# A change to a kernel

A Trainium2 kernel in raw Bass for eight cores. Each change is traced through the code before it is run; then its result is given, and at the end why.

## The inputs

From the reference program:

~~~python
D_MODEL = 1024
BATCH = 8
SEQ = 2048
DEPTH = 1
DEC_BATCH = 128
DEC_SEQ = 4
PAST_LEN = 16384
D_MIX = D_MODEL
D_CONV = D_MIX // 2
D_POOL = D_MIX - D_CONV
POOL_WINDOWS = (2, 4, 8, 16)
N_POOL_GROUPS = len(POOL_WINDOWS)
POOL_GC = D_POOL // N_POOL_GROUPS
POOL_MAX = max(POOL_WINDOWS)
CONV_W = 3
D_IN = 4 * D_CONV + 2 * D_POOL
EPS = 1e-6
def setup_inputs(seed: int = 0) -> dict:
    key = jax.random.key(seed)
    ks = jax.random.split(key, 12)
    f32 = jnp.float32
    x_prompt = jax.random.normal(ks[0], (BATCH, SEQ, D_MODEL), f32)
    x_sample = jax.random.normal(ks[1], (DEC_BATCH, DEC_SEQ, D_MODEL), f32)
    state_conv = jax.random.normal(ks[2], (DEPTH, DEC_BATCH, CONV_W - 1, D_CONV), f32)
    state_pool = jax.random.normal(ks[3], (DEPTH, DEC_BATCH, POOL_MAX - 1, D_POOL), f32)
    norm_g = 1.0 + 0.02 * jax.random.normal(ks[4], (DEPTH, D_MODEL), f32)
    w_in = jax.random.normal(ks[5], (DEPTH, D_MODEL, D_IN), f32) * D_MODEL ** -0.5
    conv_w = jax.random.normal(ks[6], (DEPTH, CONV_W, D_CONV), f32) * CONV_W ** -0.5
    pool_w = jax.random.normal(ks[7], (DEPTH, N_POOL_GROUPS, POOL_GC, POOL_GC), f32) * POOL_GC ** -0.5
    pool_scale = 1.0 + 0.02 * jax.random.normal(ks[8], (DEPTH, D_POOL), f32)
    w_out = jax.random.normal(ks[9], (DEPTH, D_MIX, D_MODEL), f32) * D_MIX ** -0.5
    final_g = 1.0 + 0.02 * jax.random.normal(ks[10], (D_MODEL,), f32)
    return {"x_prompt": x_prompt, "x_sample": x_sample,
            "state_conv": state_conv, "state_pool": state_pool,
            "norm_g": norm_g, "w_in": w_in, "conv_w": conv_w, "pool_w": pool_w,
            "pool_scale": pool_scale, "w_out": w_out, "final_g": final_g}
~~~

## The kernel

This version passes the check below. Parts that the changes do not touch are left out, as marked.

~~~python
import contextlib
import numpy as np
import concourse.bass as bass
import concourse.mybir as mybir
from concourse.bass_utils import run_bass_kernel_spmd
F32 = mybir.dt.float32
BF16 = mybir.dt.bfloat16
AF = mybir.ActivationFunctionType
ALU = mybir.AluOpType
N_CORES = 8
D = 1024
NKC = 8
SEQ = 2048
NS = 16
TPOS = 4
EPS = 1e-6
COL_B, COL_C, COL_U, COL_ZA, COL_V, COL_ZB = 0, 512, 1024, 1536, 2048, 2560
COLS = {"b": COL_B, "c": COL_C, "u": COL_U, "za": COL_ZA, "v": COL_V, "zb": COL_ZB}
WINDOWS = (2, 4, 8, 16)
GS_DOWN = (3, 2, 1, 0)
S = 4
NXS = 8
NH = 3
W_PIECES = [[(COL_V + 128 * g, 128)] for g in GS_DOWN] + [[(COL_ZB, 512)]] + [
    [(COL_U + 128 * j, 128), (COL_C + 128 * j, 128), (COL_ZA + 128 * j, 128), (COL_B + 128 * j, 128)]
    for j in range(4)]
def _w_in_layout():
    off = 0
    table = {}
    rng = []
    for k, subs in enumerate(W_PIECES):
        p0 = off
        for (c0, n) in subs:
            for c in range(c0, c0 + n, 128):
                table[c] = (k, off + (c - c0), n)
            off += NKC * n
        rng.append((p0, off))
    return table, rng, off
W_TABLE, W_RNG, W_TOT = _w_in_layout()
class Count:
    def __init__(self, sem, keys):
        self.sem = sem
        self.keys = list(keys)
        self.number = {k: i + 1 for i, k in enumerate(self.keys)}
        self.raised = 0
    def n(self, key):
        return self.number[key]
    def up(self, key):
        assert self.keys[self.raised] == key, (self.keys[self.raised], key)
        self.raised += 1
        return self.sem
class Steps:
    def __init__(self, sem):
        self.sem = sem
        self.n = 0
    def up(self):
        self.n += 1
        return self.sem
class Engine:
    def __init__(self, e):
        self.e = e
        self.seen = {}
    def wait_ge(self, sem, value):
        if self.seen.get(sem.name, 0) < value:
            self.seen[sem.name] = value
            self.e.wait_ge(sem, value)
def build_program():
    nc = bass.Bass("TRN2", target_bir_lowering=False)
    def din(name, shape):
        return nc.dram_tensor(name, list(shape), F32, kind="ExternalInput")
    def dout(name, shape):
        return nc.dram_tensor(name, list(shape), F32, kind="ExternalOutput")
    xp = din("xp", [SEQ, D]).ap()
    xs_d = din("xs", [NS * TPOS, D]).ap()
    sc_d = din("sc", [128, 4, 2 * NS]).ap()
    sp_d = din("sp", [128, 4, 15 * NS]).ap()
    ng_d = din("ng", [128, D]).ap()
    win_d = din("w_in", [128, W_TOT]).ap()
    cw_d = din("cw", [128, 12]).ap()
    pw_d = din("pw", [4, 128, 128]).ap().rearrange("g c d -> c g d")
    psc_d = din("psc", [128, 4]).ap()
    wout_d = din("w_out", [128, NKC * D]).ap()
    fg_d = din("fg", [128, D]).ap()
    yp = dout("yp", [SEQ, D]).ap()
    ys_d = dout("ys", [NS * TPOS, D]).ap()
    ncp_d = dout("ncp", [128, 4, 2]).ap()
# ... lines 87 to 89 left out
    with contextlib.ExitStack() as es:
        def sb(name, shape, dt=F32):
            return es.enter_context(nc.sbuf_tensor(name, list(shape), dt))
        def ps(name, shape, dt=F32):
            return es.enter_context(nc.psum_tensor(name, list(shape), dt))
        def sem(name):
            return es.enter_context(nc.semaphore(name))
        w_in = sb("w_in_bf", [128, W_TOT], BF16)
        w_out = sb("w_out_bf", [128, 2, NKC, 512], BF16)
        pw = sb("pw_bf", [128, 4, 128], BF16)
        gb = sb("gb", [128, D])
        fgb = sb("fgb", [128, D])
        cw = sb("cw_sb", [128, 12])
        psc = sb("psc_sb", [128, 4])
        ident_bf = sb("ident_bf", [128, 128], BF16)
        invcnt = sb("invcnt", [128, 16])
        neghalf = sb("neghalf", [128, 1])
        tmpfix = sb("tmpfix", [128, 16])
        xt = [sb(f"xt{i}", [128, D]) for i in range(NXS)]
        xt_s = sb("xt_s", [128, D])
        xsb = [sb(f"xsb{i}", [128, D], BF16) for i in range(2)]
        hT = [sb(f"hT{i}", [128, NKC, 512], BF16) for i in range(2)]
        hT_s = sb("hT_s", [128, NKC, 64], BF16)
        NSUB = 17
        ssx = sb("ssx", [128, NSUB])
        rx = sb("rx", [128, NSUB])
# ... lines 116 to 134 left out
        pT = ps("pT", [128, 1024], BF16)
        pP = [ps(f"pP{i}", [128, 512]) for i in range(4)]
        pW = ps("pW", [128, 512])
        pO = [ps("pO0", [128, 512]), ps("pO1", [128, 512])]
        pT3 = pT[:].rearrange("p (k t) -> p k t", k=NKC)
        pO0b3 = pO[0].bitcast(BF16)[:].rearrange("p (k t) -> p k t", k=NKC)
        def rows(gs):
            return 64 if gs == 16 else 128
        def xtile(gs):
            return xt_s if gs == 16 else xt[gs % NXS]
        def ntok(b):
            return 64 if b == S else 512
        def unit(b):
            return 16 if b == S else 1
        def hT_of(b):
            return hT_s if b == S else hT[b % 2]
        def mix_of(b):
            return mix_s if b == S else mix
        def pooled_of(b, g):
            return pooledS[g] if b == S else pooled[g]
        def cu(b, j, lo, hi):
            return cu_ext_s[:, j, lo:hi] if b == S else cu_ext[:, j, lo:hi]
        def vx(b, g, lo, hi):
            return v_ext_s[:, g, lo:hi] if b == S else v_ext[:, g, lo:hi]
        def v_new(b, g):
            return vx(b, g, 15 * unit(b), 15 * unit(b) + ntok(b))
        def cu_new(b, j):
            return cu(b, j, 2 * unit(b), 2 * unit(b) + ntok(b))
        def sbz_of(b, g):
            return sbz_s[:, g, :] if b == S else sbz[g][:, :]
        def sa_of(b, j):
            return sa_s[:, :] if b == S else sa[j % 2][:, :]
        def A_of(b, j):
            return Ab_s[:, :] if b == S else Ab[j % 2][:, :]
        GROUP = {0: (0, S), 1: (1,), 2: (2,), 3: (3,)}
        CHUNKS = []
# ... lines 171 to 175 left out
        PLACE = {c: i for i, c in enumerate(CHUNKS)}
        SUBS = [0, 1, 2, 3, 16] + list(range(4, 16))
        OUTS = [0, 1, 16, 2, 3] + list(range(4, 16))
        BG = [(x, g) for b in range(4) for x in GROUP[b] for g in GS_DOWN]
        BJ = [(x, j) for b in range(4) for j in range(4) for x in GROUP[b]]
        PB = [(b, g) for b in range(4) for g in GS_DOWN]
        PJ = [(b, j) for b in range(4) for j in range(4)]
        SQ = ["warm"] + [("x", gs) for gs in SUBS[:5]] + [("x", gs) for gs in range(4, 8)]
        SQ += [("h", gs) for gs in OUTS[:5]]
        SQ += [("x", gs) for gs in range(8, 12)] + [("h", gs) for gs in range(4, 8)]
        SQ += [("x", gs) for gs in range(12, 16)] + [("h", gs) for gs in range(8, 16)]
        pe_tr = Count(sem("pe_tr"), SUBS)
        pe_ch = Count(sem("pe_ch"), CHUNKS)
        pe_pw = Count(sem("pe_pw"), PB[:4] + [(S, "all")] + PB[4:])
        pe_out = Count(sem("pe_out"), [(gs, h) for gs in OUTS for h in range(2)])
        a_sq = Count(sem("a_sq"), SQ)
        a_ev = Count(sem("a_ev"), [gs for gs in SUBS if gs not in (1, 3)])
        a_ch = Count(sem("a_ch"), [c for c in CHUNKS if c[1] in ("v", "zb", "u", "za")])
        a_t1 = Count(sem("a_t1"), BJ)
        d_init = Count(sem("d_init"), ["halo"])
        d_xs = Count(sem("d_xs"), [0, 1, 2, 3, 16] + list(range(8, 16)))
        d_ev = Count(sem("d_ev"), [1, 3])
        d_ch = Count(sem("d_ch"), [c for c in CHUNKS if c[1] in ("c", "b")])
        d_pl = Count(sem("d_pl"), BG)
        d_vr = Count(sem("d_vr"), PB[:12])
# ... lines 201 to 203 left out
        d_th = Count(sem("d_th"), [(gs, h) for gs in OUTS for h in range(2)])
        d_ty = Count(sem("d_ty"), OUTS)
        d_own = Steps(sem("d_own"))
        p_id = Count(sem("p_id"), ["neghalf", "bf"])
        p_rx = Count(sem("p_rx"), SUBS)
        p_xs = Count(sem("p_xs"), range(4, 8))
        p_sum = Count(sem("p_sum"), BG)
# ... lines 211 to 214 left out
        m_g = sem("m_g")
        m_const = sem("m_const")
# ... lines 217 to 220 left out
        m_w = [sem(f"m_w{k}") for k in range(len(W_PIECES))]
        m_wo = [sem(f"m_wo{h}") for h in range(2)]
        m_y = [sem(f"m_y{i}") for i in range(NH)]
        def evac(chunk):
            return a_ch if chunk[1] in ("v", "zb", "u", "za") else d_ch
        def x_landed(gs):
            return (m_xs, 16) if gs == 16 else (m_x[gs % NXS], 16 * (gs // NXS + 1))
        def hslot(gs):
            return OUTS.index(gs) % NH
        def stores_of_slot(gs):
            return OUTS.index(gs) // NH
        block = es.enter_context(nc.Block())
        @block.tensor
        def _(t):
            pe = Engine(t)
            def transposes(gs, q, alt=False):
                m = rows(gs)
                bank = pO0b3 if alt else pT3
                if gs in (4, 5, 6, 7):
                    pe.wait_ge(p_xs.sem, p_xs.n(gs))
                else:
                    pe.wait_ge(d_xs.sem, d_xs.n(gs))
                pe.wait_ge(p_id.sem, p_id.n("bf"))
                if alt and gs == 3:
                    pe.wait_ge(d_ev.sem, d_ev.n(1))
                if not alt and a_ev.n(gs) > 1:
                    pe.wait_ge(a_ev.sem, a_ev.n(gs) - 1)
                for kc in range(NKC):
                    ins = t.transpose(out=bank[:, kc, 0:m], in_=xsb[q][0:m, kc * 128:(kc + 1) * 128],
                                      identity=ident_bf[0:m, 0:m])
                ins.then_inc(pe_tr.up(gs), 1)
            def project(b, kind, i):
                c = (b, kind, i)
                place = PLACE[c]
                n = ntok(b)
                bank = pP[place % 4]
                if place >= 4:
                    was = CHUNKS[place - 4]
                    pe.wait_ge(evac(was).sem, evac(was).n(was))
                piece, off, width = W_TABLE[COLS[kind] + 128 * i]
                pe.wait_ge(m_w[piece], 16)
                if kind == "v":
                    for gs in ([16] if b == S else range(4 * b, 4 * b + 4)):
                        if gs in (1, 3):
                            pe.wait_ge(d_ev.sem, d_ev.n(gs))
                        else:
                            pe.wait_ge(a_ev.sem, a_ev.n(gs))
                for kc in range(NKC):
                    ins = t.matmul(bank[:, 0:n], lhsT=w_in[:, off + kc * width:off + kc * width + 128],
                                   rhs=hT_of(b)[:, kc, 0:n], start=(kc == 0), stop=(kc == NKC - 1))
                ins.then_inc(pe_ch.up(c), 1)
            def pool_map(b, g):
                pe.wait_ge(d_pl.sem, d_pl.n((b, g)))
                pe.wait_ge(m_pw, 16)
                if (b, g) != (0, 3):
                    before = (S, 0) if (b, g) == (1, 3) else PB[PB.index((b, g)) - 1]
                    pe.wait_ge(d_yb.sem, d_yb.n(before))
                t.matmul(pW[:, :], lhsT=pw[:, g, :], rhs=pooled[g][:, :], start=True,
                         stop=True).then_inc(pe_pw.up((b, g)), 1)
            def pool_map_sample():
                pe.wait_ge(d_pl.sem, d_pl.n((S, 0)))
                pe.wait_ge(d_yb.sem, d_yb.n((0, 0)))
                for g in GS_DOWN:
                    ins = t.matmul(pW[:, g * 64:(g + 1) * 64], lhsT=pw[:, g, :], rhs=pooledS[g][:, :], start=True,
                                   stop=True)
                ins.then_inc(pe_pw.up((S, "all")), 1)
            def project_out(b, gs, first=False):
# ... lines 288 to 294 left out
                for h, i in seq:
                    kc = order[i]
                    if kc >= 4:
                        pe.wait_ge(d_yb.sem, d_yb.n((b, kc - 4)))
                    else:
                        pe.wait_ge(d_ya.sem, d_ya.n((b, kc)))
                    if i == 0:
                        pe.wait_ge(m_wo[h], 16)
                        if gs == 0:
                            pe.wait_ge(d_ev.sem, d_ev.n(3))
                        else:
                            was = OUTS[OUTS.index(gs) - 1]
                            pe.wait_ge(d_th.sem, d_th.n((was, h)))
                    ins = t.matmul(pO[h][0:m, :], lhsT=mix_of(b)[:, kc, c0:c0 + m], rhs=w_out[:, h, kc, :],
                                   start=(i == 0), stop=(i == 7))
                    if i == 7:
                        ins.then_inc(pe_out.up((gs, h)), 1)
            for gs in range(4):
                transposes(gs, gs % 2, alt=(gs % 2 == 1))
            for g in GS_DOWN:
                project(0, "v", g)
                if g == 3:
# ... lines 317 to 352 left out
        def _(t):
            act = Engine(t)
            def square(kind, gs):
                m = rows(gs)
                if kind == "x":
                    act.wait_ge(*x_landed(gs))
                else:
                    act.wait_ge(d_th.sem, d_th.n((gs, 1)))
                act.wait_ge(a_sq.sem, a_sq.n((kind, gs)) - 1)
                src = xtile(gs) if kind == "x" else hsb[hslot(gs)]
                dst = ssx if kind == "x" else ssh
                t.activation(out=junk[0:m, :], in_=src[0:m, :], func=AF.Square,
                             accum_out=dst[0:m, gs:gs + 1]).then_inc(a_sq.up((kind, gs)), 1)
            def evacuate(gs):
                m = rows(gs)
                act.wait_ge(pe_tr.sem, pe_tr.n(gs))
                c0 = 0 if gs == 16 else (gs % 4) * 128
                dst = hT_of(S if gs == 16 else gs // 4)
                t.activation(out=dst[:, :, c0:c0 + m], in_=pT3[:, :, 0:m],
                             func=AF.Copy).then_inc(a_ev.up(gs), 1)
            def bank_of(c):
                return pP[PLACE[c] % 4][:, 0:ntok(c[0])]
            def take_v(b, g):
                c = (b, "v", g)
                act.wait_ge(pe_ch.sem, pe_ch.n(c))
                if b == 0:
                    act.wait_ge(d_init.sem, d_init.n("halo"))
                elif b != S:
                    act.wait_ge(d_vr.sem, d_vr.n((b - 1, g)))
                t.activation(out=v_new(b, g), in_=bank_of(c), func=AF.Copy).then_inc(a_ch.up(c), 1)
            def take_zb(b, g):
                c = (b, "zb", g)
                act.wait_ge(pe_ch.sem, pe_ch.n(c))
                if b not in (0, S):
                    act.wait_ge(d_yb.sem, d_yb.n((b - 1, g)))
                t.activation(out=sbz_of(b, g), in_=bank_of(c), func=AF.Silu).then_inc(a_ch.up(c), 1)
            def take_u(b, j):
                c = (b, "u", j)
                act.wait_ge(pe_ch.sem, pe_ch.n(c))
                if b == 0:
                    act.wait_ge(d_init.sem, d_init.n("halo"))
                elif b != S:
                    act.wait_ge(d_cr.sem, d_cr.n((b - 1, j)))
                t.activation(out=cu_new(b, j), in_=bank_of(c), func=AF.Copy).then_inc(a_ch.up(c), 1)
            def sa_A_free(b, j):
                if b == S:
                    return (S, j - 1) if j > 0 else None
                if j >= 2:
                    return (b, j - 2)
                return (b - 1, j + 2) if b > 0 else None
            def take_za(b, j):
                c = (b, "za", j)
                act.wait_ge(pe_ch.sem, pe_ch.n(c))
                if sa_A_free(b, j):
                    act.wait_ge(d_ya.sem, d_ya.n(sa_A_free(b, j)))
                t.activation(out=sa_of(b, j), in_=bank_of(c), func=AF.Silu).then_inc(a_ch.up(c), 1)
            def first_tap(b, j):
                act.wait_ge(d_ch.sem, d_ch.n((b, "c", j)))
                act.wait_ge(m_const, 48)
                if b == S:
                    act.wait_ge(m_sc, 16)
                if sa_A_free(b, j):
                    act.wait_ge(d_ya.sem, d_ya.n(sa_A_free(b, j)))
                t.activation(out=A_of(b, j), in_=cu(b, j, 0, ntok(b)), func=AF.Copy,
                             scale=cw[:, 3 * j:3 * j + 1]).then_inc(a_t1.up((b, j)), 1)
            act.wait_ge(p_id.sem, p_id.n("neghalf"))
            t.activation(out=junk[:, 0:1], in_=neghalf[:, 0:1], func=AF.Silu).then_inc(a_sq.up("warm"), 1)
            for gs in SUBS[:5]:
                square("x", gs)
            evacuate(0)
            evacuate(2)
            for g in GS_DOWN:
                take_v(0, g)
                if g == 3:
# ... lines 427 to 466 left out
        def _(t):
            dve = Engine(t)
            def normalise(gs, q):
                m = rows(gs)
                dve.wait_ge(p_rx.sem, p_rx.n(gs))
                dve.wait_ge(m_g, 16)
                if gs in (2, 3):
                    dve.wait_ge(pe_tr.sem, pe_tr.n(gs - 2))
                elif gs == 16:
                    dve.wait_ge(pe_tr.sem, pe_tr.n(2))
                elif gs >= 8:
                    dve.wait_ge(pe_tr.sem, pe_tr.n(gs - 2))
                t.scalar_tensor_tensor(out=xsb[q][0:m, :], in0=xtile(gs)[0:m, :], scalar=rx[0:m, gs:gs + 1],
                                       in1=gb[0:m, :], op0=ALU.mult, op1=ALU.mult).then_inc(d_xs.up(gs), 1)
            def evacuate(gs):
                dve.wait_ge(pe_tr.sem, pe_tr.n(gs))
                t.tensor_copy(out=hT[0][:, :, gs * 128:(gs + 1) * 128],
                              in_=pO0b3[:, :, :]).then_inc(d_ev.up(gs), 1)
            def pool_diff(b, g):
                w = WINDOWS[g]
                u = unit(b)
                dve.wait_ge(p_sum.sem, p_sum.n((b, g)))
                first = t.scalar_tensor_tensor(
                    out=pooled_of(b, g)[:, :], in0=wsb[w][:, 15 * u:15 * u + ntok(b)], scalar=1.0 / w,
                    in1=v_new(b, g), op0=ALU.mult, op1=ALU.subtract)
                if b != 0:
                    first.then_inc(d_pl.up((b, g)), 1)
                else:
                    first.then_inc(d_own.up(), 1)
                    dve.wait_ge(d_own.sem, d_own.n)
                    n = w - 1
                    t.tensor_tensor(out=tmpfix[:, 0:n], in0=wsb[w][:, 15:15 + n], in1=invcnt[:, 0:n],
                                    op=ALU.mult).then_inc(d_own.up(), 1)
                    dve.wait_ge(d_own.sem, d_own.n)
                    t.tensor_tensor(out=pooled[g][:, 0:n], in0=tmpfix[:, 0:n], in1=v_ext[:, g, 15:15 + n],
                                    op=ALU.subtract).then_inc(d_pl.up((b, g)), 1)
                if b < 3:
                    dve.wait_ge(d_pl.sem, d_pl.n((b, g)))
                    t.tensor_copy(out=v_ext[:, g, 0:15], in_=v_ext[:, g, 512:527]).then_inc(d_vr.up((b, g)), 1)
            def pool_out(b, g, bank, key):
                dve.wait_ge(pe_pw.sem, pe_pw.n(key))
                dve.wait_ge(a_ch.sem, a_ch.n((b, "zb", g)))
                dve.wait_ge(m_const, 48)
                t.scalar_tensor_tensor(out=mix_of(b)[:, 4 + g, :], in0=bank, scalar=psc[:, g:g + 1],
                                       in1=sbz_of(b, g), op0=ALU.mult, op1=ALU.mult).then_inc(d_yb.up((b, g)), 1)
            def bank_of(c):
                return pP[PLACE[c] % 4][:, 0:ntok(c[0])]
            def times_c(b, j):
                c = (b, "c", j)
                dve.wait_ge(pe_ch.sem, pe_ch.n(c))
                dve.wait_ge(a_ch.sem, a_ch.n((b, "u", j)))
                t.tensor_tensor(out=cu_new(b, j), in0=bank_of(c), in1=cu_new(b, j),
                                op=ALU.mult).then_inc(d_ch.up(c), 1)
            def conv(b, j):
                c = (b, "b", j)
                u = unit(b)
                n = ntok(b)
                A = A_of(b, j)
                dve.wait_ge(pe_ch.sem, pe_ch.n(c))
                dve.wait_ge(a_ch.sem, a_ch.n((b, "za", j)))
                t.tensor_tensor(out=sa_of(b, j), in0=bank_of(c), in1=sa_of(b, j),
                                op=ALU.mult).then_inc(d_ch.up(c), 1)
# ... lines 529 to 542 left out
            def residual(gs):
                m = rows(gs)
                k = hslot(gs)
                for h in range(2):
                    dve.wait_ge(pe_out.sem, pe_out.n((gs, h)))
                    if gs == 16:
                        dve.wait_ge(p_xs.sem, p_xs.n(7))
                    elif stores_of_slot(gs):
                        dve.wait_ge(m_y[k], 16 * stores_of_slot(gs))
                    t.tensor_tensor(out=hsb[k][0:m, h * 512:(h + 1) * 512], in0=pO[h][0:m, :],
                                    in1=xtile(gs)[0:m, h * 512:(h + 1) * 512],
                                    op=ALU.add).then_inc(d_th.up((gs, h)), 1)
            def out_norm(gs):
                m = rows(gs)
                k = hslot(gs)
                dve.wait_ge(p_rh.sem, p_rh.n(gs))
                dve.wait_ge(a_sq.sem, a_sq.n(("h", gs)))
                t.scalar_tensor_tensor(out=hsb[k][0:m, :], in0=hsb[k][0:m, :], scalar=rh[0:m, gs:gs + 1],
                                       in1=fgb[0:m, :], op0=ALU.mult, op1=ALU.mult).then_inc(d_ty.up(gs), 1)
            t.memset(v_ext[:, :, 0:15], 0.0)
            t.memset(cu_ext[:, :, 0:2], 0.0)
            for i in range(16):
                ins = t.memset(invcnt[:, i:i + 1], 1.0 / (i + 1))
            ins.then_inc(d_init.up("halo"), 1)
            normalise(0, 0)
            normalise(1, 1)
            evacuate(1)
            normalise(2, 0)
            normalise(3, 1)
            evacuate(3)
            normalise(16, 0)
            for g in GS_DOWN:
                pool_diff(0, g)
# ... lines 576 to 615 left out
        def _(t):
            pool = Engine(t)
            def w_piece(k):
                lo, hi = W_RNG[k]
                t.dma_start(out=w_in[:, lo:hi], in_=win_d[:, lo:hi]).then_inc(m_w[k], 16)
            def w_out_half(h):
                t.dma_start(out=w_out[:, h, :, :].rearrange("p k c -> p (k c)"),
                            in_=wout_d[:, h * NKC * 512:(h + 1) * NKC * 512]).then_inc(m_wo[h], 16)
            def rstd(kind, gs):
                m = rows(gs)
                src, dst, done = (ssx, rx, p_rx) if kind == "x" else (ssh, rh, p_rh)
                pool.wait_ge(a_sq.sem, a_sq.n((kind, gs)))
                t.tensor_scalar(out=dst[0:m, gs:gs + 1], in0=src[0:m, gs:gs + 1], scalar1=1.0 / D, scalar2=EPS,
                                op0=ALU.mult, op1=ALU.add).then_inc(p_own.up(), 1)
                pool.wait_ge(p_own.sem, p_own.n)
                t.tensor_tensor(out=dst[0:m, gs:gs + 1], in0=dst[0:m, gs:gs + 1], in1=neghalf[0:m, :],
                                op=ALU.pow).then_inc(done.up(gs), 1)
            def normalise(gs, q):
                for h in range(2):
                    cs = slice(h * 512, (h + 1) * 512)
                    pool.wait_ge(p_rx.sem, p_rx.n(gs))
                    t.tensor_scalar(out=hsb[2][:, cs], in0=xtile(gs)[:, cs], scalar1=rx[:, gs:gs + 1], scalar2=1.0,
                                    op0=ALU.mult, op1=ALU.mult).then_inc(p_own.up(), 1)
                    pool.wait_ge(p_own.sem, p_own.n)
                    pool.wait_ge(m_g, 16)
                    pool.wait_ge(pe_tr.sem, pe_tr.n(16 if gs == 4 else 3 if gs == 5 else gs - 2))
                    ins = t.tensor_tensor(out=xsb[q][:, cs], in0=hsb[2][:, cs], in1=gb[:, cs], op=ALU.mult)
                    ins.then_inc(p_xs.up(gs) if h == 1 else p_own.up(), 1)
            def window_sums(b, g):
                w = WINDOWS[g]
                u = unit(b)
                need = {w: 15}
                ww = w
                while ww > 2:
                    need[ww // 2] = need[ww] - ww // 2
                    ww //= 2
                hi = 15 * u + ntok(b)
                pool.wait_ge(a_ch.sem, a_ch.n((b, "v", g)))
                if b == S:
                    pool.wait_ge(m_sp, 16)
                for ww in sorted(need):
                    lo = need[ww] * u
                    sh = ww // 2
                    last = BG.index((b, g))
                    used = [k for k in BG[:last] if WINDOWS[k[1]] == ww]
                    if used:
                        pool.wait_ge(d_pl.sem, d_pl.n(used[-1]))
                    if p_own.n:
                        pool.wait_ge(p_own.sem, p_own.n)
                    if last:
                        pool.wait_ge(p_sum.sem, last)
                    if ww == 2:
                        in0, in1 = vx(b, g, lo, hi), vx(b, g, lo - u, hi - u)
                    else:
                        in0, in1 = wsb[sh][:, lo:hi], wsb[sh][:, lo - sh * u:hi - sh * u]
                    ins = t.tensor_tensor(out=wsb[ww][:, lo:hi], in0=in0, in1=in1, op=ALU.add)
                    ins.then_inc(p_sum.up((b, g)) if ww == w else p_own.up(), 1)
            t.memset(ident_bf[:], 0.0).then_inc(p_own.up(), 1)
            t.memset(neghalf[:], -0.5).then_inc(p_id.up("neghalf"), 1)
            pool.wait_ge(p_own.sem, p_own.n)
            t.affine_select(out=ident_bf[:], in_=ident_bf[:], compare_op=ALU.not_equal, fill=1.0, base=0,
                            pattern=[[-1, 128]], channel_multiplier=1).then_inc(p_id.up("bf"), 1)
            pool.wait_ge(p_id.sem, p_id.n("neghalf"))
            rstd("x", 0)
            rstd("x", 1)
            pool.wait_ge(*x_landed(2))
            w_piece(0)
            rstd("x", 2)
            rstd("x", 3)
            for k in range(1, 4):
                w_piece(k)
            t.dma_start(out=pw[:], in_=pw_d).then_inc(m_pw, 16)
            rstd("x", 16)
            w_piece(4)
            w_piece(5)
            for g in GS_DOWN:
                window_sums(0, g)
                if g > 0:
                    w_piece(9 - g)
            w_out_half(0)
            w_out_half(1)
            for g in GS_DOWN:
# ... lines 698 to 719 left out
        def _(t):
            sp = Engine(t)
            def load_x(gs):
                if gs == 16:
                    t.dma_start(out=xt_s[0:64, :], in_=xs_d[:, :]).then_inc(m_xs, 16)
                    return
                if gs >= NXS:
                    sp.wait_ge(d_th.sem, d_th.n((gs - NXS, 1)))
                t.dma_start(out=xt[gs % NXS][:, :], in_=xp[gs * 128:(gs + 1) * 128, :]).then_inc(m_x[gs % NXS], 16)
            def store_y(gs):
                m = rows(gs)
                k = hslot(gs)
                sp.wait_ge(d_ty.sem, d_ty.n(gs))
                dst = ys_d[:, :] if gs == 16 else yp[gs * 128:(gs + 1) * 128, :]
                t.dma_start(out=dst, in_=hsb[k][0:m, :]).then_inc(m_y[k], 16)
            load_x(0)
            t.dma_start(out=gb[:], in_=ng_d).then_inc(m_g, 16)
            for gs in (1, 2, 3, 16):
                load_x(gs)
            t.dma_start(out=cw[:], in_=cw_d).then_inc(m_const, 16)
            t.dma_start(out=psc[:], in_=psc_d).then_inc(m_const, 16)
            t.dma_start(out=v_ext_s[:, :, 0:240], in_=sp_d).then_inc(m_sp, 16)
            t.dma_start(out=cu_ext_s[:, :, 0:32], in_=sc_d).then_inc(m_sc, 16)
            t.dma_start(out=fgb[:], in_=fg_d).then_inc(m_const, 16)
            sp.wait_ge(m_w[4], 16)
            load_x(4)
            load_x(5)
            sp.wait_ge(m_w[5], 16)
            load_x(6)
            load_x(7)
            for gs in OUTS[:5]:
                store_y(gs)
                if gs + NXS < 16:
                    load_x(gs + NXS)
            sp.wait_ge(a_ch.sem, a_ch.n((S, "v", 0)))
            sp.wait_ge(m_sp, 16)
            t.dma_start(out=nps_d, in_=v_ext_s[:, :, 64:304]).then_inc(m_stout, 16)
            sp.wait_ge(d_ch.sem, d_ch.n((S, "c", 3)))
            t.dma_start(out=ncs_d, in_=cu_ext_s[:, :, 64:96]).then_inc(m_stout, 16)
            for gs in OUTS[5:13]:
                store_y(gs)
                if gs + NXS < 16:
                    load_x(gs + NXS)
            sp.wait_ge(a_ch.sem, a_ch.n((3, "v", 0)))
            t.dma_start(out=npp_d, in_=v_ext[:, :, 512:527]).then_inc(m_stout, 16)
            sp.wait_ge(d_ch.sem, d_ch.n((3, "c", 3)))
            t.dma_start(out=ncp_d, in_=cu_ext[:, :, 512:514]).then_inc(m_stout, 16)
            for gs in OUTS[13:]:
                store_y(gs)
            sp.wait_ge(m_stout, 16 * 4)
            for k in range(NH):
                sp.wait_ge(m_y[k], 16 * len([gs for gs in OUTS if hslot(gs) == k]))
            t.nop()
    return nc
_NC_CACHE = {}
def _piece_major(w, pieces):
    outs = []
    for subs in pieces:
        for (c0, n) in subs:
            outs.append(w[:, c0:c0 + n].reshape(NKC, 128, n).transpose(1, 0, 2).reshape(128, NKC * n))
    return np.ascontiguousarray(np.concatenate(outs, axis=1))
def kernel(x_prompt, x_sample, state_conv, state_pool, norm_g, w_in, conv_w, pool_w, pool_scale, w_out, final_g):
    f = np.float32
    x_prompt = np.asarray(x_prompt, f); x_sample = np.asarray(x_sample, f)
    state_conv = np.asarray(state_conv, f); state_pool = np.asarray(state_pool, f)
    w_in2 = _piece_major(np.asarray(w_in, f)[0], W_PIECES)
    w_out2 = _piece_major(np.asarray(w_out, f)[0], [[(0, 512)], [(512, 512)]])
    ng = np.ascontiguousarray(np.broadcast_to(np.asarray(norm_g, f)[0].reshape(1, D), (128, D)))
    fg = np.ascontiguousarray(np.broadcast_to(np.asarray(final_g, f).reshape(1, D), (128, D)))
    cw = np.ascontiguousarray(np.asarray(conv_w, f)[0].T.reshape(4, 128, 3).transpose(1, 0, 2).reshape(128, 12))
    psc = np.ascontiguousarray(np.asarray(pool_scale, f)[0].reshape(4, 128).T)
    pw = np.ascontiguousarray(np.asarray(pool_w, f)[0])
# ... lines 792 to 795 left out
    for c in range(N_CORES):
        sl = slice(NS * c, NS * (c + 1))
        in_maps.append({
            "xp": np.ascontiguousarray(x_prompt[c]),
            "xs": np.ascontiguousarray(x_sample[sl].transpose(1, 0, 2).reshape(NS * TPOS, D)),
            "sc": np.ascontiguousarray(state_conv[0, sl].reshape(NS, 2, 4, 128).transpose(3, 2, 1, 0).reshape(128, 4, 2 * NS)),
            "sp": np.ascontiguousarray(state_pool[0, sl].reshape(NS, 15, 4, 128).transpose(3, 2, 1, 0).reshape(128, 4, 15 * NS)),
            "ng": ng, "w_in": w_in2, "cw": cw, "pw": pw, "psc": psc, "w_out": w_out2, "fg": fg,
        })
    res = run_bass_kernel_spmd(nc, in_maps, core_ids=list(range(N_CORES)))
    R = res.results
# ... lines 807 to 817 left out
~~~

## The check

Each version is built for the chip and then run in the instruction-level simulator with its race detector on. The run must end, and the outputs must be finite and agree with the reference within bounds. A version can fail by a data race, a semaphore race, a deadlock, NaN or inf, wrong values, a read of memory that it has not written, or a refusal by the build. The simulator fills memory that was never written with NaN and refuses most reads of bytes that still belong to an earlier tile.

## Change 1, to the kernel above

~~~diff
--- before.py
+++ after.py
@@ -74,13 +74,12 @@
     xs_d = din("xs", [NS * TPOS, D]).ap()
     sc_d = din("sc", [128, 4, 2 * NS]).ap()
     sp_d = din("sp", [128, 4, 15 * NS]).ap()
-    ng_d = din("ng", [128, D]).ap()
+    gains_d = din("gains", [1, 2 * D]).ap()
     win_d = din("w_in", [128, W_TOT]).ap()
     cw_d = din("cw", [128, 12]).ap()
     pw_d = din("pw", [4, 128, 128]).ap().rearrange("g c d -> c g d")
     psc_d = din("psc", [128, 4]).ap()
     wout_d = din("w_out", [128, NKC * D]).ap()
-    fg_d = din("fg", [128, D]).ap()
     yp = dout("yp", [SEQ, D]).ap()
     ys_d = dout("ys", [NS * TPOS, D]).ap()
     ncp_d = dout("ncp", [128, 4, 2]).ap()
@@ -104,6 +103,7 @@
         ident_bf = sb("ident_bf", [128, 128], BF16)
         invcnt = sb("invcnt", [128, 16])
         neghalf = sb("neghalf", [128, 1])
+        ones = sb("ones_row", [1, 128])
         tmpfix = sb("tmpfix", [128, 16])
         xt = [sb(f"xt{i}", [128, D]) for i in range(NXS)]
         xt_s = sb("xt_s", [128, D])
@@ -176,6 +176,7 @@
         PLACE = {c: i for i, c in enumerate(CHUNKS)}
         SUBS = [0, 1, 2, 3, 16] + list(range(4, 16))
         OUTS = [0, 1, 16, 2, 3] + list(range(4, 16))
+        HALVES = [(gs, h) for gs in range(4) for h in range(2)] + [16] + list(range(4, 16))
         BG = [(x, g) for b in range(4) for x in GROUP[b] for g in GS_DOWN]
         BJ = [(x, j) for b in range(4) for j in range(4) for x in GROUP[b]]
         PB = [(b, g) for b in range(4) for g in GS_DOWN]
@@ -184,17 +185,20 @@
         SQ += [("h", gs) for gs in OUTS[:5]]
         SQ += [("x", gs) for gs in range(8, 12)] + [("h", gs) for gs in range(4, 8)]
         SQ += [("x", gs) for gs in range(12, 16)] + [("h", gs) for gs in range(8, 16)]
-        pe_tr = Count(sem("pe_tr"), SUBS)
+        pe_g = Count(sem("pe_g"), range(4))
+        pe_tr = Count(sem("pe_tr"), HALVES)
         pe_ch = Count(sem("pe_ch"), CHUNKS)
         pe_pw = Count(sem("pe_pw"), PB[:4] + [(S, "all")] + PB[4:])
         pe_out = Count(sem("pe_out"), [(gs, h) for gs in OUTS for h in range(2)])
         a_sq = Count(sem("a_sq"), SQ)
-        a_ev = Count(sem("a_ev"), [gs for gs in SUBS if gs not in (1, 3)])
+        a_g = Count(sem("a_g"), [2, 3])
+        a_ev = Count(sem("a_ev"), SUBS)
         a_ch = Count(sem("a_ch"), [c for c in CHUNKS if c[1] in ("v", "zb", "u", "za")])
         a_t1 = Count(sem("a_t1"), BJ)
         d_init = Count(sem("d_init"), ["halo"])
-        d_xs = Count(sem("d_xs"), [0, 1, 2, 3, 16] + list(range(8, 16)))
-        d_ev = Count(sem("d_ev"), [1, 3])
+        d_g = Count(sem("d_g"), [0, 1])
+        d_xs = Count(sem("d_xs"), [k for k in HALVES if k not in range(4, 8)])
+        d_ev = Count(sem("d_ev"), range(4))
         d_ch = Count(sem("d_ch"), [c for c in CHUNKS if c[1] in ("c", "b")])
         d_pl = Count(sem("d_pl"), BG)
         d_vr = Count(sem("d_vr"), PB[:12])
@@ -204,7 +208,7 @@
         d_th = Count(sem("d_th"), [(gs, h) for gs in OUTS for h in range(2)])
         d_ty = Count(sem("d_ty"), OUTS)
         d_own = Steps(sem("d_own"))
-        p_id = Count(sem("p_id"), ["neghalf", "bf"])
+        p_id = Count(sem("p_id"), ["neghalf", "ones", "bf"])
         p_rx = Count(sem("p_rx"), SUBS)
         p_xs = Count(sem("p_xs"), range(4, 8))
         p_sum = Count(sem("p_sum"), BG)
@@ -233,20 +237,35 @@
         @block.tensor
         def _(t):
             pe = Engine(t)
-            def transposes(gs, q, alt=False):
+            def spread_gains():
+                pe.wait_ge(m_g, 32)
+                pe.wait_ge(p_id.sem, p_id.n("ones"))
+                for i in range(4):
+                    t.matmul(pP[i][:, :], lhsT=ones[:, :], rhs=xt[4 + i // 2][0:1, (i % 2) * 512:(i % 2 + 1) * 512], start=True,
+                             stop=True).then_inc(pe_g.up(i), 1)
+            def first_transposes(gs):
+                bank = pO0b3 if gs % 2 else pT3
+                pe.wait_ge(p_id.sem, p_id.n("bf"))
+                if gs >= 2:
+                    pe.wait_ge(a_ev.sem, a_ev.n(gs - 2))
+                    pe.wait_ge(d_ev.sem, d_ev.n(gs - 2))
+                for h in range(2):
+                    pe.wait_ge(d_xs.sem, d_xs.n((gs, h)))
+                    for kc in range(4 * h, 4 * h + 4):
+                        ins = t.transpose(out=bank[:, kc, :], in_=xsb[gs % 2][:, kc * 128:(kc + 1) * 128],
+                                          identity=ident_bf[:, :])
+                    ins.then_inc(pe_tr.up((gs, h)), 1)
+            def transposes(gs, q):
                 m = rows(gs)
-                bank = pO0b3 if alt else pT3
                 if gs in (4, 5, 6, 7):
                     pe.wait_ge(p_xs.sem, p_xs.n(gs))
                 else:
                     pe.wait_ge(d_xs.sem, d_xs.n(gs))
-                pe.wait_ge(p_id.sem, p_id.n("bf"))
-                if alt and gs == 3:
-                    pe.wait_ge(d_ev.sem, d_ev.n(1))
-                if not alt and a_ev.n(gs) > 1:
-                    pe.wait_ge(a_ev.sem, a_ev.n(gs) - 1)
+                if gs == 16:
+                    pe.wait_ge(d_ev.sem, d_ev.n(2))
+                pe.wait_ge(a_ev.sem, a_ev.n(gs) - 1)
                 for kc in range(NKC):
-                    ins = t.transpose(out=bank[:, kc, 0:m], in_=xsb[q][0:m, kc * 128:(kc + 1) * 128],
+                    ins = t.transpose(out=pT3[:, kc, 0:m], in_=xsb[q][0:m, kc * 128:(kc + 1) * 128],
                                       identity=ident_bf[0:m, 0:m])
                 ins.then_inc(pe_tr.up(gs), 1)
             def project(b, kind, i):
@@ -257,14 +276,16 @@
                 if place >= 4:
                     was = CHUNKS[place - 4]
                     pe.wait_ge(evac(was).sem, evac(was).n(was))
+                else:
+                    pe.wait_ge(d_g.sem, d_g.n(1))
+                    pe.wait_ge(a_g.sem, a_g.n(3))
                 piece, off, width = W_TABLE[COLS[kind] + 128 * i]
                 pe.wait_ge(m_w[piece], 16)
                 if kind == "v":
                     for gs in ([16] if b == S else range(4 * b, 4 * b + 4)):
-                        if gs in (1, 3):
+                        pe.wait_ge(a_ev.sem, a_ev.n(gs))
+                        if gs < 4:
                             pe.wait_ge(d_ev.sem, d_ev.n(gs))
-                        else:
-                            pe.wait_ge(a_ev.sem, a_ev.n(gs))
                 for kc in range(NKC):
                     ins = t.matmul(bank[:, 0:n], lhsT=w_in[:, off + kc * width:off + kc * width + 128],
                                    rhs=hT_of(b)[:, kc, 0:n], start=(kc == 0), stop=(kc == NKC - 1))
@@ -301,6 +322,7 @@
                     if i == 0:
                         pe.wait_ge(m_wo[h], 16)
                         if gs == 0:
+                            pe.wait_ge(a_ev.sem, a_ev.n(3))
                             pe.wait_ge(d_ev.sem, d_ev.n(3))
                         else:
                             was = OUTS[OUTS.index(gs) - 1]
@@ -309,8 +331,9 @@
                                    start=(i == 0), stop=(i == 7))
                     if i == 7:
                         ins.then_inc(pe_out.up((gs, h)), 1)
+            spread_gains()
             for gs in range(4):
-                transposes(gs, gs % 2, alt=(gs % 2 == 1))
+                first_transposes(gs)
             for g in GS_DOWN:
                 project(0, "v", g)
                 if g == 3:
@@ -363,6 +386,10 @@
                 dst = ssx if kind == "x" else ssh
                 t.activation(out=junk[0:m, :], in_=src[0:m, :], func=AF.Square,
                              accum_out=dst[0:m, gs:gs + 1]).then_inc(a_sq.up((kind, gs)), 1)
+            def first_evacuate(gs):
+                act.wait_ge(pe_tr.sem, pe_tr.n((gs, 0)))
+                t.activation(out=hT[0][:, 0:4, gs * 128:(gs + 1) * 128], in_=(pO0b3 if gs % 2 else pT3)[:, 0:4, :],
+                             func=AF.Copy).then_inc(a_ev.up(gs), 1)
             def evacuate(gs):
                 m = rows(gs)
                 act.wait_ge(pe_tr.sem, pe_tr.n(gs))
@@ -408,7 +435,7 @@
                 t.activation(out=sa_of(b, j), in_=bank_of(c), func=AF.Silu).then_inc(a_ch.up(c), 1)
             def first_tap(b, j):
                 act.wait_ge(d_ch.sem, d_ch.n((b, "c", j)))
-                act.wait_ge(m_const, 48)
+                act.wait_ge(m_const, 32)
                 if b == S:
                     act.wait_ge(m_sc, 16)
                 if sa_A_free(b, j):
@@ -417,10 +444,19 @@
                              scale=cw[:, 3 * j:3 * j + 1]).then_inc(a_t1.up((b, j)), 1)
             act.wait_ge(p_id.sem, p_id.n("neghalf"))
             t.activation(out=junk[:, 0:1], in_=neghalf[:, 0:1], func=AF.Silu).then_inc(a_sq.up("warm"), 1)
-            for gs in SUBS[:5]:
-                square("x", gs)
-            evacuate(0)
-            evacuate(2)
+            for i in (2, 3):
+                act.wait_ge(pe_g.sem, pe_g.n(i))
+                t.activation(out=fgb[:, (i - 2) * 512:(i - 1) * 512], in_=pP[i][:, :],
+                             func=AF.Copy).then_inc(a_g.up(i), 1)
+            square("x", 0)
+            square("x", 1)
+            first_evacuate(0)
+            square("x", 2)
+            first_evacuate(1)
+            square("x", 3)
+            first_evacuate(2)
+            first_evacuate(3)
+            square("x", 16)
             for g in GS_DOWN:
                 take_v(0, g)
                 if g == 3:
@@ -469,19 +505,26 @@
             def normalise(gs, q):
                 m = rows(gs)
                 dve.wait_ge(p_rx.sem, p_rx.n(gs))
-                dve.wait_ge(m_g, 16)
-                if gs in (2, 3):
-                    dve.wait_ge(pe_tr.sem, pe_tr.n(gs - 2))
-                elif gs == 16:
-                    dve.wait_ge(pe_tr.sem, pe_tr.n(2))
+                if gs == 16:
+                    dve.wait_ge(pe_tr.sem, pe_tr.n((2, 1)))
                 elif gs >= 8:
                     dve.wait_ge(pe_tr.sem, pe_tr.n(gs - 2))
                 t.scalar_tensor_tensor(out=xsb[q][0:m, :], in0=xtile(gs)[0:m, :], scalar=rx[0:m, gs:gs + 1],
                                        in1=gb[0:m, :], op0=ALU.mult, op1=ALU.mult).then_inc(d_xs.up(gs), 1)
-            def evacuate(gs):
-                dve.wait_ge(pe_tr.sem, pe_tr.n(gs))
-                t.tensor_copy(out=hT[0][:, :, gs * 128:(gs + 1) * 128],
-                              in_=pO0b3[:, :, :]).then_inc(d_ev.up(gs), 1)
+            def first_normalise(gs):
+                dve.wait_ge(p_rx.sem, p_rx.n(gs))
+                dve.wait_ge(d_g.sem, d_g.n(1))
+                if gs >= 2:
+                    dve.wait_ge(pe_tr.sem, pe_tr.n((gs - 2, 1)))
+                for h in range(2):
+                    cs = slice(h * 512, (h + 1) * 512)
+                    t.scalar_tensor_tensor(out=xsb[gs % 2][:, cs], in0=xt[gs][:, cs], scalar=rx[:, gs:gs + 1],
+                                           in1=gb[:, cs], op0=ALU.mult,
+                                           op1=ALU.mult).then_inc(d_xs.up((gs, h)), 1)
+            def first_evacuate(gs):
+                dve.wait_ge(pe_tr.sem, pe_tr.n((gs, 1)))
+                t.tensor_copy(out=hT[0][:, 4:8, gs * 128:(gs + 1) * 128],
+                              in_=(pO0b3 if gs % 2 else pT3)[:, 4:8, :]).then_inc(d_ev.up(gs), 1)
             def pool_diff(b, g):
                 w = WINDOWS[g]
                 u = unit(b)
@@ -506,7 +549,7 @@
             def pool_out(b, g, bank, key):
                 dve.wait_ge(pe_pw.sem, pe_pw.n(key))
                 dve.wait_ge(a_ch.sem, a_ch.n((b, "zb", g)))
-                dve.wait_ge(m_const, 48)
+                dve.wait_ge(m_const, 32)
                 t.scalar_tensor_tensor(out=mix_of(b)[:, 4 + g, :], in0=bank, scalar=psc[:, g:g + 1],
                                        in1=sbz_of(b, g), op0=ALU.mult, op1=ALU.mult).then_inc(d_yb.up((b, g)), 1)
             def bank_of(c):
@@ -556,6 +599,7 @@
                 m = rows(gs)
                 k = hslot(gs)
                 dve.wait_ge(p_rh.sem, p_rh.n(gs))
+                dve.wait_ge(a_g.sem, a_g.n(3))
                 dve.wait_ge(a_sq.sem, a_sq.n(("h", gs)))
                 t.scalar_tensor_tensor(out=hsb[k][0:m, :], in0=hsb[k][0:m, :], scalar=rh[0:m, gs:gs + 1],
                                        in1=fgb[0:m, :], op0=ALU.mult, op1=ALU.mult).then_inc(d_ty.up(gs), 1)
@@ -564,12 +608,12 @@
             for i in range(16):
                 ins = t.memset(invcnt[:, i:i + 1], 1.0 / (i + 1))
             ins.then_inc(d_init.up("halo"), 1)
-            normalise(0, 0)
-            normalise(1, 1)
-            evacuate(1)
-            normalise(2, 0)
-            normalise(3, 1)
-            evacuate(3)
+            for i in range(2):
+                dve.wait_ge(pe_g.sem, pe_g.n(i))
+                t.tensor_copy(out=gb[:, i * 512:(i + 1) * 512], in_=pP[i][:, :]).then_inc(d_g.up(i), 1)
+            for gs in range(4):
+                first_normalise(gs)
+                first_evacuate(gs)
             normalise(16, 0)
             for g in GS_DOWN:
                 pool_diff(0, g)
@@ -637,8 +681,8 @@
                     t.tensor_scalar(out=hsb[2][:, cs], in0=xtile(gs)[:, cs], scalar1=rx[:, gs:gs + 1], scalar2=1.0,
                                     op0=ALU.mult, op1=ALU.mult).then_inc(p_own.up(), 1)
                     pool.wait_ge(p_own.sem, p_own.n)
-                    pool.wait_ge(m_g, 16)
-                    pool.wait_ge(pe_tr.sem, pe_tr.n(16 if gs == 4 else 3 if gs == 5 else gs - 2))
+                    pool.wait_ge(d_g.sem, d_g.n(1))
+                    pool.wait_ge(pe_tr.sem, pe_tr.n((3, 1) if gs == 4 else 16 if gs == 5 else gs - 2))
                     ins = t.tensor_tensor(out=xsb[q][:, cs], in0=hsb[2][:, cs], in1=gb[:, cs], op=ALU.mult)
                     ins.then_inc(p_xs.up(gs) if h == 1 else p_own.up(), 1)
             def window_sums(b, g):
@@ -670,28 +714,30 @@
                         in0, in1 = wsb[sh][:, lo:hi], wsb[sh][:, lo - sh * u:hi - sh * u]
                     ins = t.tensor_tensor(out=wsb[ww][:, lo:hi], in0=in0, in1=in1, op=ALU.add)
                     ins.then_inc(p_sum.up((b, g)) if ww == w else p_own.up(), 1)
+            t.memset(neghalf[:], -0.5).then_inc(p_id.up("neghalf"), 1)
+            t.memset(ones[:], 1.0).then_inc(p_id.up("ones"), 1)
             t.memset(ident_bf[:], 0.0).then_inc(p_own.up(), 1)
-            t.memset(neghalf[:], -0.5).then_inc(p_id.up("neghalf"), 1)
             pool.wait_ge(p_own.sem, p_own.n)
             t.affine_select(out=ident_bf[:], in_=ident_bf[:], compare_op=ALU.not_equal, fill=1.0, base=0,
                             pattern=[[-1, 128]], channel_multiplier=1).then_inc(p_id.up("bf"), 1)
             pool.wait_ge(p_id.sem, p_id.n("neghalf"))
             rstd("x", 0)
             rstd("x", 1)
-            pool.wait_ge(*x_landed(2))
             w_piece(0)
             rstd("x", 2)
+            w_piece(1)
             rstd("x", 3)
-            for k in range(1, 4):
-                w_piece(k)
+            w_piece(2)
+            w_piece(3)
+            w_piece(4)
             t.dma_start(out=pw[:], in_=pw_d).then_inc(m_pw, 16)
+            w_piece(5)
+            w_piece(6)
             rstd("x", 16)
-            w_piece(4)
-            w_piece(5)
+            w_piece(7)
+            w_piece(8)
             for g in GS_DOWN:
                 window_sums(0, g)
-                if g > 0:
-                    w_piece(9 - g)
             w_out_half(0)
             w_out_half(1)
             for g in GS_DOWN:
@@ -732,19 +778,19 @@
                 sp.wait_ge(d_ty.sem, d_ty.n(gs))
                 dst = ys_d[:, :] if gs == 16 else yp[gs * 128:(gs + 1) * 128, :]
                 t.dma_start(out=dst, in_=hsb[k][0:m, :]).then_inc(m_y[k], 16)
-            load_x(0)
-            t.dma_start(out=gb[:], in_=ng_d).then_inc(m_g, 16)
-            for gs in (1, 2, 3, 16):
+            for i in range(2):
+                t.dma_start(out=xt[4 + i][0:1, :], in_=gains_d[:, i * D:(i + 1) * D]).then_inc(m_g, 16)
+            for gs in (0, 1, 2, 3, 16):
                 load_x(gs)
             t.dma_start(out=cw[:], in_=cw_d).then_inc(m_const, 16)
             t.dma_start(out=psc[:], in_=psc_d).then_inc(m_const, 16)
             t.dma_start(out=v_ext_s[:, :, 0:240], in_=sp_d).then_inc(m_sp, 16)
             t.dma_start(out=cu_ext_s[:, :, 0:32], in_=sc_d).then_inc(m_sc, 16)
-            t.dma_start(out=fgb[:], in_=fg_d).then_inc(m_const, 16)
-            sp.wait_ge(m_w[4], 16)
+            sp.wait_ge(m_w[5], 16)
+            sp.wait_ge(pe_g.sem, pe_g.n(3))
             load_x(4)
             load_x(5)
-            sp.wait_ge(m_w[5], 16)
+            sp.wait_ge(m_w[6], 16)
             load_x(6)
             load_x(7)
             for gs in OUTS[:5]:
@@ -784,8 +830,7 @@
     state_conv = np.asarray(state_conv, f); state_pool = np.asarray(state_pool, f)
     w_in2 = _piece_major(np.asarray(w_in, f)[0], W_PIECES)
     w_out2 = _piece_major(np.asarray(w_out, f)[0], [[(0, 512)], [(512, 512)]])
-    ng = np.ascontiguousarray(np.broadcast_to(np.asarray(norm_g, f)[0].reshape(1, D), (128, D)))
-    fg = np.ascontiguousarray(np.broadcast_to(np.asarray(final_g, f).reshape(1, D), (128, D)))
+    gains = np.ascontiguousarray(np.concatenate([np.asarray(norm_g, f)[0], np.asarray(final_g, f)]).reshape(1, 2 * D))
     cw = np.ascontiguousarray(np.asarray(conv_w, f)[0].T.reshape(4, 128, 3).transpose(1, 0, 2).reshape(128, 12))
     psc = np.ascontiguousarray(np.asarray(pool_scale, f)[0].reshape(4, 128).T)
     pw = np.ascontiguousarray(np.asarray(pool_w, f)[0])
@@ -800,7 +845,7 @@
             "xs": np.ascontiguousarray(x_sample[sl].transpose(1, 0, 2).reshape(NS * TPOS, D)),
             "sc": np.ascontiguousarray(state_conv[0, sl].reshape(NS, 2, 4, 128).transpose(3, 2, 1, 0).reshape(128, 4, 2 * NS)),
             "sp": np.ascontiguousarray(state_pool[0, sl].reshape(NS, 15, 4, 128).transpose(3, 2, 1, 0).reshape(128, 4, 15 * NS)),
-            "ng": ng, "w_in": w_in2, "cw": cw, "pw": pw, "psc": psc, "w_out": w_out2, "fg": fg,
+            "gains": gains, "w_in": w_in2, "cw": cw, "pw": pw, "psc": psc, "w_out": w_out2,
         })
     res = run_bass_kernel_spmd(nc, in_maps, core_ids=list(range(N_CORES)))
     R = res.results
~~~

### Trace

1. Hunks, in order.
- Inputs: `ng_d`, `fg_d` become `gains_d` [1, 2048].
- SBUF: `ones` [1,128] fp32 added.
- `HALVES`: keys `(gs, h)` for gs 0-3, then 16, 4..15. `pe_tr`, `d_xs`, `a_ev`, `d_ev` are renumbered; `pe_g`, `a_g`, `d_g` are new; `p_id` gains "ones".
- PE: `spread_gains` into pP[0..3]; `first_transposes` by halves into pT / pO[0]; `transposes` only into pT; new waits in `project` and `project_out`.
- ACT: `first_evacuate` of kc 0-3; fgb copies; `m_const` 48 to 32.
- DVE: gb copies; `first_normalise`; `first_evacuate` of kc 4-7; `a_g` wait in `out_norm`.
- Pool: gb wait, swapped waits for gs 4 and 5, memset order, weight DMA order.
- SP: gains into row 0 of xt[4] and xt[5], `pe_g` wait before `load_x(4)`. Host: `gains`.

2. Gain spreading. SP writes `xt[4 + i][0:1, :]`, each with +16 on `m_g`. PE waits `m_g` 32, the full sum of both DMAs, so no partial count is mistaken for one landing. `ones` is written by a Pool memset under `p_id` 2. Operands are `ones[:, :]` [1,128] and a [1,512] row: K=1, M=128, N=512, one bank each, both starting at partition 0. i=0,1 read xt[4] halves, i=2,3 read xt[5] halves. All 128 output rows equal the gain. Legal and initialised.

3. Is the staging row overwritten too soon? SP does `sp.wait_ge(pe_g.sem, pe_g.n(3))` = 4 before `load_x(4)` and `load_x(5)`. PE matmuls complete in program order, per the Trainium skill's TensorE page, so 4 means all four reads are over. Closed.

4. Readers of gb and fgb. DVE copies pP[0], pP[1] to gb after pe_g 1 and 2; `first_normalise` waits `d_g` 2. The later `normalise` has no gb wait, but it is on DVE after that wait. Pool waits `d_g.n(1)` = 2. ACT copies pP[2], pP[3] to fgb; `out_norm` waits `a_g` 2. The first projections at places 0-3 wait d_g 2 and a_g 2 before reusing pP. Here each bank has one reader, and PE moves to a different one. Closed.

5. Counter orders. pe_tr: (0,0)=1, (0,1)=2, ... (3,1)=8, 16=9, 4=10. DVE raises d_xs as (0,0),(0,1),...,(3,1),16, matching. ACT raises a_ev 0,1,2,3, with 16 next (its call is in left-out lines); a_sq remains warm, x0, x1, x2, x3, x16. p_id: "neghalf" 1, "ones" 2, "bf" 3, in Pool issue order. No assertion is tripped by a printed line.

6. Start-up deadlock? ACT runs square 0, square 1, then first_evacuate(0). Pool's rstd 0 and 1 need only those squares. DVE normalises 0, PE transposes 0, ACT and DVE evacuate 0, then square 2 goes. Later tile 2 needs pe_tr (0,1), a_ev(0) and d_ev(0), all already reached. Tile 3 needs tile 1's likewise. SP's `m_w[5]` depends on Pool reaching `w_piece(5)`, before rstd 16. No cycle.

7. Swapped waits in Pool's `normalise`: gs 4 now waits (3,1)=8, gs 5 waits 16=9. Tile 16 uses xsb[0]; could tile 4 overwrite it while PE still reads? The slot passed for 4 is in left-out lines. Pool runs all `window_sums(0, g)` first on the printed path; the last waits a_ch (0,v,0), behind PE's project (0,v,0). Whether transpose 16 precedes that is left out, so no finding rests here.

8. Constants: m_const now receives cw and psc only, 32, and the printed waits say 32. A wait inside the left-out part of `conv` is unseen.

9. Now the halved transposes. pT is [128,1024] bf16: 2048 bytes, exactly one PSUM bank. pO[0] viewed as bf16 is likewise one bank. For gs=0, h=0 PE writes kc 0-3 of pT, increments pe_tr to 1, and for h=1 waits only `d_xs.n((0, 1))` = 2 before writing kc 4-7 into the same bank.

10. What does ACT do at that time? `act.wait_ge(pe_tr.sem, pe_tr.n((gs, 0)))` is 1 for gs=0, followed by a read of `pT3[:, 0:4, :]`. Bytes 0-1023 are disjoint from the 1024-2047 that PE is writing, but the bank and all four quadrants are the same. Does anything make PE's second half wait for a_ev(0), or ACT wait for pe_tr 2? PE's `a_ev` wait is only under `if gs >= 2` and names gs-2; ACT names (gs,0). Nothing orders them. The Trainium skill's PSUM page says that TensorE writing while ScalarE reads one bank × quadrant is a collision even at disjoint columns, without arbitration.

11. Second pair: DVE waits pe_tr (gs,1) and reads `[:, 4:8, :]` of the bank while ACT may still read `[:, 0:4, :]`. `first_evacuate` on DVE has no a_ev wait. Two reads by different engines in one bank × quadrant collide too, per that page. The same pairs recur for gs=1 and 3 in pO[0] and gs=2 in pT. ACT may come late to gs=0 because of square 1, but then its [128, 4, 128] copy and DVE's copy both become free to start; each schedule leaves some pair open.

12. Reuse of these banks afterwards: first_transposes(2) waits a_ev(0) and d_ev(0); transposes(16) waits d_ev(2) and a_ev(3); project_out gs=0 waits both for 3. Between tiles the banks are guarded; only within a tile they are not.

13. hT[0] is written by ACT in kc 0:4 and DVE in 4:8, disjoint SBUF; project waits both. Values would be right if the banks were free of conflict.

14. Weighing: the unordered PE/ACT and ACT/DVE accesses to one PSUM bank in the first four tiles come early and stand on every schedule as missing order. The swapped waits of step 7 are only possible trouble and would come later. Forecast: a race report for a PSUM bank conflict on pT or pO[0].

Verdict before the run: it fails with a data race (chance of passing: 13 in 100).

### Result

The version failed with a data race.

~~~text
PsumBankConflict: PSUM bank conflict (core 0): Activation READ(pT) and the earlier PE WRITE(pT) both use PSUM bank 0, partitions 0-31, and nothing orders them: the earlier instruction is PE instruction #12 and engine Activation is only synchronized with PE instructions through #8.
Prior Instruction I-62 :  PE Matmult out=[dt.bfloat16@pT_set+896:[[1024, 128], [1, 128]]] in=[dt.bfloat16@ident_bf_set:[[128, 128], [1, 128]], dt.bfloat16@xsb0_set+896:[[1024, 128], [1, 128]]] start_tensor_calc=True stop_tensor_calc=True is_transpose=True tile_size=(128, 128) tile_position=(0, 0)  update:S[pe_tr]++1
Current Instruction I-1714 : ACT Activation out=[dt.bfloat16@hT0_set:[[4096, 128], [512, 4], [1, 128]]] in=[dt.bfloat16@pT_set:[[1024, 128], [1, 512]], 0, 1, 0] func=ActivationFunctionType.Copy  update:S[a_ev]++1
~~~

## Trying a fix

Steps 9 to 11 found it. PE #12 is I-62, kc 7 of tile 0 (offset 896); Activation waited only through #8, kc 3. A repair can separate the halves: pT for PE/ACT and pO[0] for PE/DVE close both pairs, while half-by-half overlap stays.

~~~diff
--- before.py
+++ after.py
@@ -245,10 +245,9 @@
                              stop=True).then_inc(pe_g.up(i), 1)
             def first_transposes(gs):
-                bank = pO0b3 if gs % 2 else pT3
                 pe.wait_ge(p_id.sem, p_id.n("bf"))
-                if gs >= 2:
-                    pe.wait_ge(a_ev.sem, a_ev.n(gs - 2))
-                    pe.wait_ge(d_ev.sem, d_ev.n(gs - 2))
                 for h in range(2):
+                    bank, freed = ((pT3, a_ev), (pO0b3, d_ev))[h]
+                    if gs > 0:
+                        pe.wait_ge(freed.sem, freed.n(gs - 1))
                     pe.wait_ge(d_xs.sem, d_xs.n((gs, h)))
                     for kc in range(4 * h, 4 * h + 4):
@@ -389,5 +388,5 @@
             def first_evacuate(gs):
                 act.wait_ge(pe_tr.sem, pe_tr.n((gs, 0)))
-                t.activation(out=hT[0][:, 0:4, gs * 128:(gs + 1) * 128], in_=(pO0b3 if gs % 2 else pT3)[:, 0:4, :],
+                t.activation(out=hT[0][:, 0:4, gs * 128:(gs + 1) * 128], in_=pT3[:, 0:4, :],
                              func=AF.Copy).then_inc(a_ev.up(gs), 1)
             def evacuate(gs):
@@ -525,5 +524,5 @@
                 dve.wait_ge(pe_tr.sem, pe_tr.n((gs, 1)))
                 t.tensor_copy(out=hT[0][:, 4:8, gs * 128:(gs + 1) * 128],
-                              in_=(pO0b3 if gs % 2 else pT3)[:, 4:8, :]).then_inc(d_ev.up(gs), 1)
+                              in_=pO0b3[:, 4:8, :]).then_inc(d_ev.up(gs), 1)
             def pool_diff(b, g):
                 w = WINDOWS[g]
~~~

PE and ACT alone use pT, PE and DVE alone use pO[0]; each rewrite waits for the previous tile's a_ev or d_ev. No count or space total changes. ACT's evacuation of tile 1 follows square 2 and tile 2's follows square 3, neither of which needs PE, so no cycle appears. Step 7's swapped slot waits and a possible m_const wait in left-out lines of conv remain the main risks. Chance of passing: 86 in 100.

The patched version passed the check.

The run confirms that separate banks for the halves remove the fault and that no later one shows in the simulator; the patched version was not run on a chip. The patch cures it and keeps the half-by-half overlap. It gives up the alternation of banks between tiles: a half of tile gs now waits for the same half of gs - 1 to be read. The forecast's two remaining risks rested on left-out lines, and neither failed the check.

## Why change 1 failed

The deciding rule is on the Trainium skill's PSUM page: accesses by two engines that nothing orders must be kept apart by bank or by 32-partition quadrant, and disjoint columns of one bank and quadrant are not enough.

Before the change, `pe_tr` rose once per tile, after all eight transposes. One engine evacuated each bank, ACT for pT and DVE for pO[0], and PE waited for that evacuation before it wrote the bank again.

A chip would be harmed where the accesses overlap: that page reports error 1004 and wrong data from colliding reads.

The trace in hindsight. The forecast was right. Steps 9 and 10 decided it, and the message names exactly their pair.

Step 11's second pair, ACT and DVE reading one bank, follows from the printed waits but is not in the message, which names one conflict only; the patched version separates it as well.

Step 7 rested on left-out lines and raised no finding; the patched version leaves the swapped Pool waits untouched and passes, so that doubt is settled for the simulator. Steps 5 and 8 also leaned on unprinted calls or waits, and the same run brought out no fault there.

To carry over. When a PSUM tile's transposes are split so that evacuation starts after the first half, check that the halves lie in different banks or in different 32-partition quadrants, or that waits order the second half's writes and the other engine's read of the first half, and also the reads of the halves where two engines make them; disjoint columns of one bank and quadrant do not suffice.
